# A change to a kernel

A Trainium2 kernel in raw Bass. Each change is traced through the code before it is run; then its result is given, and at the end why.

## The inputs

From the reference program:

~~~python
D_MODEL = 1024
BATCH = 1
SEQ = 256
DEPTH = 2
N_A = DEPTH // 2
N_B = DEPTH - N_A
N_META = 16
A_EXPAND = 128
A_HEADS = D_MODEL // A_EXPAND
A_DV = D_MODEL // A_HEADS
A_CHUNK = 64
B_HEADS = 16
B_HDIM = D_MODEL // B_HEADS
Q_BLOCK = 128
FG_BIAS_INIT = 2.0
D_FF = ((8 * D_MODEL // 3 + 63) // 64) * 64
CONV_W = 3
EPS = 1e-6
N_MIXERS = 2
N_GDN_LAYERS = (DEPTH + N_MIXERS - 1) // N_MIXERS
N_MLA_LAYERS = DEPTH // N_MIXERS
GDN_HEADS = 8
GDN_HEAD_DIM = 128
GDN_KEY_DIM = GDN_HEADS * GDN_HEAD_DIM
GDN_VALUE_DIM = GDN_HEADS * GDN_HEAD_DIM
GDN_CONV = 4
GDN_CHUNK = 64
GDN_IN = 2 * GDN_KEY_DIM + 2 * GDN_VALUE_DIM + 2 * GDN_HEADS
MLA_HEADS = 8
MLA_NOPE = 128
MLA_ROPE = 64
MLA_V = 128
MLA_Q_RANK = 384
MLA_KV_RANK = 256
MLA_IN = MLA_Q_RANK + MLA_KV_RANK + MLA_ROPE
ROPE_THETA = 10000.0
D_FF_2 = ((8 * D_MODEL + 3 * 256 - 1) // (3 * 256)) * 256
N_MOD = 6
_drawn_inputs = setup_inputs
def setup_inputs(seed=0):
    out = dict(first_inputs(seed))
    for name, value in second_inputs(seed + 1).items():
        if name != "x":
            out[name + "_2"] = value
    return out
def setup_inputs(seed=0):
    import zlib
    import numpy as np
    out = dict(_drawn_inputs(seed))
    spreads = {}
    factors = {'ada_b_2': 4.253,
     'norm_mix_g_2': 7.288,
     'norm_ffn_g_2': 5.751,
     'gdn_norm_g_2': 8.0,
     'mla_q_norm_g_2': 8.0,
     'mla_kv_norm_g_2': 8.0,
     'mla_w_uq_2': 2.704}
    for name, (base, spread) in spreads.items():
        noise = np.random.default_rng([zlib.crc32(name.encode()), seed]).standard_normal(out[name].shape)
        drawn = base * np.exp(spread * noise) if base else spread * noise
        out[name] = __import__('jax').numpy.asarray(drawn.astype(out[name].dtype))
    for name, factor in factors.items():
        out[name] = (out[name] * factor).astype(out[name].dtype)
    return out
~~~

## The kernel

This version passes the check below. Parts that the changes do not touch are left out, as marked.

~~~python
from contextlib import ExitStack
import concourse.bass as bass
from concourse import mybir
F32 = mybir.dt.float32
F32R = mybir.dt.float32r
ALU = mybir.AluOpType
ACT = mybir.ActivationFunctionType
AX = mybir.AxisListType
P = 128
D = 1024
KD = D // P
META = 16
SEQ = 256
T1 = META + SEQ
HEADS = 8
FOX_HEADS = 16
FF_TILES = 22
HALF_FF = FF_TILES // 2
CONV_LEAD = 2
EPS = 1e-6
# ... lines 21 to 62 left out
        self.sem = ctx.enter_context(nc.semaphore(name))
        self.base = 0
    def at(self, n):
        return self.base + n
    def passed(self, n):
        self.base += n
def fused_model(nc, w, params_d, consts_d, hT_d, c_d, pos_d, out_d):
    with ExitStack() as ctx:
# ... lines 71 to 85 left out
        bank = [ctx.enter_context(nc.psum_tensor(f"bank{i}", [P, 512], F32)) for i in range(8)]
        sigs = {}
        def sig(name):
            if name not in sigs:
                sigs[name] = Signal(ctx, nc, name)
            return sigs[name]
        def par(name, i=0, n=1, p0=0, p1=P):
            if isinstance(i, int):
                return params[p0:p1, PCOL[name] + i:PCOL[name] + i + n]
            return params[p0:p1, bass.ds(i + PCOL[name], n)]
        def con(name, c0=0, n=None, p0=0, p1=P):
            n = dict(CONSTS)[name] - c0 if n is None else n
            return consts[p0:p1, CCOL[name] + c0:CCOL[name] + c0 + n]
        ident, ones = con("ident"), con("ones")
# ... lines 100 to 104 left out
        starts, at = {}, 0
# ... lines 106 to 114 left out
        def each(eng, lo, hi, body, head=2):
# ... lines 116 to 170 left out
                step(r, r % SLOTS, r // SLOTS)
# ... lines 172 to 178 stand in the diff
                    if halves:
# ... lines 180 to 258 left out
                def tensor(pe):
                    def step(r, s, turn):
# ... lines 261 to 270 left out
                        for t in range(tiles):
                            o = where(r, s, t)[:, 0:width]
                            for k in range(k_tiles):
                                b = slice((t * k_tiles + k) * P, (t * k_tiles + k + 1) * P)
                                xk = k0 + k
                                begin = xk == 0
                                end = xk == (FF_TILES if halves else k_tiles) - 1
# ... lines 278 to 284 stand in the diff
                                                 stop=end)
# ... lines 286 to 368 left out
        def copy_out(name, tiles, dst, tile0, width, func=ACT.Copy, scale=1.0):
# ... lines 370 to 516 left out
                    def norm(k):
                        dve.wait_ge(ready.sem, ready.at(k + 1))
                        dve.wait_ge(gated.sem, gated.at(k + 1))
                        dve.scalar_tensor_tensor(work[:, k, 0:width], work[:, k, 0:width], gain(k), head_sq[:, k, :],
                                                 ALU.mult, ALU.mult).then_inc(normed.sem, 1)
# ... lines 522 to 704 left out
                def tile_taken(eng, event):
                    eng.wait_ge(copied_out.sem, copied_out.at(turn[event] + 1))
# ... lines 707 to 1018 left out
                closing[tile("gate", 0)] = starts["fox_gate"][0]
                opening = {tile(x, 2 * g): starts[f"fox_{x}{g}"][0] for x in "qkv" for g in range(4)}
                opening[tile("gate", 0)] = starts["fox_gate"][0]
# ... lines 1022 to 1040 left out
                def tile_taken(eng, event):
                    if event in split_at:
                        eng.wait_ge(made_low.sem, made_low.at(split_at[event] + 1))
                    else:
                        eng.wait_ge(copied_out.sem, copied_out.at(copies[event] + 1))
# ... lines 1046 to 1066 left out
                            if event == tile("gate", 0):
# ... lines 1068 to 1279 left out
                            tile_taken(act, tile("gate", 0))
# ... lines 1281 to 1294 left out
                    pool.tensor_tensor(pick[:, :], con("ident", 0, FOX_HEADS), con("ident", 32, FOX_HEADS),
                                       ALU.add).then_inc(mask_made.sem, 1)
# ... lines 1297 to 1337 left out
                self.passed = passed
# ... lines 1339 to 1344 stand in the diff
                T = g.rearrange("p h (x c) -> p (h x) c", x=2)
                room = lambda i, p0=0, p1=40: g[p0:p1, i, :]
                kbe, kdec = work[:, :, 0:P], work[:, :, P:2 * P]
                v1, S1 = kbe, kdec
                ring = [std[:, 0:SEQ], rstd[:, 0:SEQ]]
                rows = sbuf(scope, "gate_rows", [P, SEQ])
# ... lines 1351 to 1355 left out
                LoT = sbuf(scope, "lo_t", [P, 2, 4, C])
                late_q = sbuf(scope, "late_queries", [P, H, C])
                G, B, R, BR = 0, 32, 64, 96
                grown, beta, lean = (tok[:, :, i:i + H] for i in (G, B, R))
                half_done, tapped, conved, g_made = sig("gdn_half_done"), sig("tapped"), sig("conved"), sig("gates_made")
                silued, k_sq, ss_done = sig("silued"), sig("k_squared"), sig("k_sq_summed")
# ... lines 1362 to 1383 stand in the diff
                closes = lambda x, m: x == "ab" or m % 2 == 1
# ... lines 1385 to 1389 left out
                def at(pos, kind, *args):
                    plan.append((round(pos, 3), len(plan), kind, args))
# ... lines 1392 to 1396 left out
                        at(i + 0.65, "hi", item_of_tile(*t))
                    if closes(*t):
                        at(i + 0.7, "lo", item_of_tile(*t), 0)
                        at(i + 1.25, "lo", item_of_tile(*t), 1)
                at(0.6, "read", "ab", 0)
                at(0.75, "gates")
                for m in range(H):
# ... lines 1404 to 1416 stand in the diff
                    at(max(16.6 + 0.25 * h, 18.3 if h == H - 1 else 0), "silu", "q", h)
                    at(17.7 + 0.4 * h, "score", h)
                    at(17.85 + 0.4 * h, "attn", h)
                    taken = max(17.6 + h, 18.1 + 0.4 * h)
# ... lines 1421 to 1444 stand in the diff
                    slot_before |= {a: mine[i - 1] if i else None for i, a in enumerate(mine)}
# ... lines 1446 to 1450 left out
                def tile_taken(eng, x, m):
                    if x == "ab":
                        eng.wait_ge(d_step.sem, d_step.at(1))
                    elif x == "g":
                        eng.wait_ge(g_made.sem, g_made.at(m + 1))
                    else:
                        eng.wait_ge(conved.sem, conved.at(3 * conv_at[x, m] + 3))
                def left(t, s, side):
                    return t.rearrange("p u (b two s) -> p (u b) two s", two=2, s=s)[:, :, side, :]
# ... lines 1460 to 1466 left out
                def tensor(pe):
                    def product_half(x, m, half):
                        r, i = item_of_tile(x, m), turn[x, m]
                        s, t = r % SLOTS, m % 2
# ... lines 1471 to 1479 stand in the diff
                                pe.wait_ge(entry.split.sem, entry.split.at(k_ + 1))
                            pe.matmul(o, w_hi[:, s, w_], x_hi[:, k_, :], start=k_ == 0, stop=False)
# ... lines 1482 to 1497 left out
                    def spread_rows(h):
                        if h == 0:
# ... lines 1500 to 1519 stand in the diff
                            pe.wait_ge(lt_made.sem, lt_made.at(h))
# ... lines 1521 to 1530 left out
                    def level_a(u, l):
                        pe.wait_ge(lo_made.sem, lo_made.at(nth["mask", (u, l)] + 1))
# ... lines 1533 to 1540 stand in the diff
                        last.then_inc(a_done.sem, 1)
                    def level_b(u, l):
# ... lines 1543 to 1556 stand in the diff
                            pe.wait_ge(kt_out.sem, kt_out.at(3 * H))
                        else:
                            pe.wait_ge(vt_out.sem, vt_out.at(2 * m))
                        for x in range(2):
                            last = pe.transpose(bank[3][:, x * P:(x + 1) * P], v[:, m, x * C:(x + 1) * C], ident)
                        last.then_inc(v_turned.sem, 1)
# ... lines 1563 to 1570 stand in the diff
                            c = slice(x * C, (x + 1) * C)
# ... lines 1572 to 1578 stand in the diff
                            pe.matmul(bank[4 + u][:, a * SEQ:a * SEQ + P], TT[:, 2 * h, :], v[:, h, 0:C], start=True,
# ... lines 1580 to 1582 left out
                        last.then_inc(r1.sem, 1)
# ... lines 1584 to 1598 left out
                    def outputs(u):
# ... lines 1600 to 1605 left out
                        for a in range(2):
                            h = 2 * u + a
                            o = bank[2][:, a * SEQ:(a + 1) * SEQ]
                            pe.matmul(o[:, 0:C], LT[:, 2 * h, :], k[:, h, 0:C], start=True, stop=True)
                            pe.matmul(o[:, C:2 * C], S1[:, h, :], late_q[:, h, :], start=True, stop=False)
# ... lines 1611 to 1627 stand in the diff
                            steps_[kind](*args)
                def flat(t, u):
                    return t[:, 4 * u:4 * u + 4, :].rearrange("p n c -> p (n c)")
                def vector(dve):
                    def read(x, m):
# ... lines 1633 to 1643 stand in the diff
                                if tap == 2:
# ... lines 1645 to 1663 left out
                            dve.tensor_tensor_scan(rows[G:G + H, c], con("ones", p1=H), room(3, 0, H)[:, c], 0.0, ALU.mult,
                                                   ALU.add).then_inc(d_step.sem, 1)
# ... lines 1666 to 1670 left out
                    def take_tok():
                        dve.wait_ge(rows_turned.sem, rows_turned.at(1))
                        dve.tensor_copy(tok[:, :, :], bank[2][:, 0:2 * P].rearrange("p (x c) -> p x c",
                                                                                   x=2)).then_inc(tok_made.sem, 1)
                        dve.wait_ge(tok_made.sem, tok_made.at(1))
                        dve.tensor_tensor(lean[:, :, :], tok[:, :, R:R + H], tok[:, :, G:G + H],
                                          ALU.subtract).then_inc(tok_made.sem, 1)
                        dve.wait_ge(a_step.sem, a_step.at(8))
# ... lines 1679 to 1693 stand in the diff
                    def attn(h):
                        dve.wait_ge(aq_done.sem, aq_done.at(h + 1))
                        dve.wait_ge(kt_out.sem, kt_out.at(3 * h + 3))
                        dve.tensor_tensor(k[:, h, :], bank[2][:, 0:SEQ], v[:, h, :], ALU.mult).then_inc(attned.sem, 1)
                        dve.tensor_tensor(late_q[:, h, :], late_q[:, h, :], q[:, h, C:2 * C], ALU.mult).then_inc(q_dec.sem, 1)
# ... lines 1699 to 1709 stand in the diff
                            "p (a c) -> p a c", a=2)).then_inc(r2_out.sem, 1)
                    def recur3(u):
                        dve.wait_ge(r3.sem, r3.at(u + 1))
                        dve.tensor_copy(v1[:, 2 * u:2 * u + 2, :], bank[4 + u][:, SEQ:SEQ + 2 * P].rearrange(
# ... lines 1714 to 1728 stand in the diff
                        dve.wait_ge(hi_split.sem, r + 1)
                        if half:
                            dve.wait_ge(lo_half.sem, lo_half.at(r - LEAD - first + 1))
                        last = dve.tensor_tensor(w_lo[:, r % SLOTS, c], raw[:, r % SLOTS, c],
                                                 w_hi[:, r % SLOTS, c].bitcast(F32), ALU.subtract)
                        last.then_inc((lo_split if half else lo_half).sem, 1)
                    dve.memset(norm_eps[:, :], EPS * P * EPS)
# ... lines 1736 to 1742 stand in the diff
                lo_half = sig("lo_half_split")
                def scalar(act):
                    def read(x, m):
# ... lines 1746 to 1755 stand in the diff
                        column = ("qkv".index(x) * H + m) * 4 + 3
                        act.activation({"k": k, "q": q, "v": v}[x][:, m, :], o, ACT.Copy,
                                       scale=par("gdn_conv", column)).then_inc(tapped.sem, 1)
# ... lines 1759 to 1770 left out
                    def roots():
                        act.wait_ge(ss_done.sem, ss_done.at(H))
                        act.wait_ge(d_step.sem, d_step.at(7))
                        act.activation(room(4, B, B + H), bank[3][B:B + H, 0:SEQ], ACT.Ln,
                                       bias=eps_col[B:B + H, 0:1]).then_inc(a_step.sem, 1)
                        act.wait_ge(d_step.sem, d_step.at(9))
                        act.activation(rows[BR:BR + H, :], room(5, B, B + H), ACT.Exp).then_inc(a_step.sem, 1)
                    def take_tok():
                        act.wait_ge(tok_made.sem, tok_made.at(1))
                        act.activation(beta[:, :, :], tok[:, :, B:B + H], ACT.Exp).then_inc(a_step.sem, 1)
# ... lines 1781 to 1804 stand in the diff
                            wait_b(act, *slot_before[u, l])
                        act.activation(LoT[:, u // 2, :, :], bank[4 + u][:, :].rearrange("p (n c) -> p n c", n=4),
                                       ACT.Copy).then_inc(lot_out.sem, 1)
                    def turn_v(m):
# ... lines 1809 to 1818 left out
                    def square_q(u):
                        act.wait_ge(r3.sem, r3.at(u + 1))
                        act.activation(flat(TT, u).rearrange("p (a t) -> p a t", a=2), q[:, 2 * u:2 * u + 2, :], ACT.Square,
                                       scale=float(P * EPS ** 0.5)).then_inc(q_sq.sem, 1)
                    def outputs(u):
                        act.wait_ge(o_done.sem, o_done.at(u + 1))
# ... lines 1825 to 1847 stand in the diff
                    act.wait_ge(conved.sem, conved.at(3 * len(conv_at)))
                    act.wait_ge(g_made.sem, g_made.at(H))
                    act.sem_inc(item_out.sem, len(names))
                def gpsimd(pool):
                    def square(m):
# ... lines 1853 to 1856 left out
                    def first_level(u):
                        n = slice(4 * u, 4 * u + 4)
                        pool.wait_ge(lt_made.sem, lt_made.at(2 * u + 2))
                        pool.tensor_tensor(TT[:, n, :], LT[:, n, :], con("levels", 0, P).unsqueeze(1).broadcast_to([P, 4, P]),
                                           ALU.mult).then_inc(tt_first.sem, 1)
                        pool.wait_ge(tt_first.sem, tt_first.at(2 * u + 1))
                        pool.tensor_tensor(TT[:, n, :], ident.unsqueeze(1).broadcast_to([P, 4, P]), TT[:, n, :],
                                           ALU.subtract).then_inc(tt_first.sem, 1)
                    def mask(u, l):
                        if slot_before[u, l]:
                            wait_a(pool, *slot_before[u, l])
# ... lines 1868 to 1883 stand in the diff
                def passed():
                    entry.passed()
# ... lines 1886 to 1899 stand in the diff
# ... lines 1900 to 1914 left out
        with ExitStack() as outer:
# ... lines 1916 to 1929 stand in the diff
            k_nope = sbuf(outer, "k_nope", [P, 2 * HEADS, SEQ])
            q_mla = sbuf(outer, "q_mla", [P, HEADS + HEADS // 2, SEQ])
# ... lines 1932 to 2012 left out
def attention(nc, sbuf, sig, bank, name, n_heads, dv, chunks, logits, v_tok, out, con, ident, row_add=None):
# ... lines 2014 to 2019 left out
    pt_off, at = {}, 0
# ... lines 2021 to 2178 left out
    tiles = [(part, t) for part, n in parts for t in range(n)]
# ... lines 2180 to 2253 left out
    def put(name, v, at=0):
# ... lines 2255 to 2287 left out
    row, col = np.arange(P)[:, None], np.arange(P)[None, :]
# ... lines 2289 to 2293 left out
    levels = [(row // (2 * s) == col // (2 * s)) & (row % (2 * s) < s) & (col % (2 * s) >= s)
              for s in (1, 2, 4, 8, 16, 32, 64)]
# ... lines 2296 to 2320 left out
~~~

## The check

Each version is built for the chip and then run in the instruction-level simulator with its race detector on. The run must end, and the outputs must be finite and agree with the reference within bounds. A version can fail by a data race, a semaphore race, a deadlock, NaN or inf, wrong values, a read of memory that it has not written, or a refusal by the build. The simulator fills memory that was never written with NaN and refuses most reads of bytes that still belong to an earlier tile.

## Change 1, to the kernel above

~~~diff
--- before.py
+++ after.py
@@ -172,7 +172,7 @@
         class Product:
             def __init__(self, name, tiles, k_tiles, x_hi, x_lo, cols, act_out=None, dve_out=None, pool_out=None,
                          halves=False, signals=(), dve_late=None, act_late=None, entry=None, sums=None,
-                         sqrt_next=False, room=None, room_free=None, room_ready=None, squares=None, x_ready=None, x_step=1):
+                         sqrt_next=False, room=None, room_free=None, room_ready=None, squares=None, x_ready=None, x_step=1, x_pair=1):
                 first, n, blocks = starts[name]
                 width = cols[1] - cols[0]
                 def where(r, s, t):
@@ -278,7 +278,7 @@
                                 if entry and isinstance(r, int) and r == first and t == 0:
                                     pe.wait_ge(entry.split.sem, entry.split.at(k + 1))
                                 if x_ready and isinstance(r, int) and r <= first + 1:
-                                    pe.wait_ge(x_ready.sem, x_ready.at(x_step * (xk + 1)))
+                                    pe.wait_ge(x_ready.sem, x_ready.at(x_step * (xk // x_pair + 1)))
                                 pe.matmul(o, w_hi[:, s, b], x_hi[:, xk, cols[0]:cols[1]], start=begin, stop=False)
                                 pe.matmul(o, w_hi[:, s, b], x_lo[:, xk, cols[0]:cols[1]], start=False, stop=False)
                                 last = pe.matmul(o, w_lo[:, s, b], x_hi[:, xk, cols[0]:cols[1]], start=False,
@@ -1339,6 +1339,7 @@
         class Gdn:
             def __init__(self, scope, qkvg, both, entry, x_hi, x_lo):
                 H, C, groups, levels = HEADS, P, 4, 7
+                GATES_HELD = 4
                 q, k, v, g = (qkvg[:, i * H:(i + 1) * H, :] for i in range(4))
                 LT, TT = both[:, 0, :, :], both[:, 1, :, :]
                 decay = lambda h: v[:, h, :].rearrange("p (x c) -> p x c", x=2)
@@ -1362,22 +1363,24 @@
                 a_step, d_step, p_step = sig("gdn_act"), sig("gdn_dve"), sig("gdn_pool")
                 rows_turned, tok_made = sig("rows_turned"), sig("tok_made")
                 spread, kb_made, decayed = sig("spread"), sig("kb_made"), sig("pair_decayed")
-                br_spread = sig("beta_spread")
+                arg_made, k_turned = sig("decay_arg"), sig("k_turned")
                 kt_out, paired, lt_made = sig("k_taken"), sig("paired"), sig("lt_made")
                 tt_first, t_turned, t_first = sig("tt_first"), sig("t_turned"), sig("t_first")
                 lo_made, a_done, lot_out = sig("level_masked"), sig("lo_t_done"), sig("lo_t_out")
-                b_done, t_new, tt_new = sig("delta_done"), sig("t_updated"), sig("tt_updated")
+                b_done, t_new, tt_turned, tt_out = sig("delta_done"), sig("t_updated"), sig("tt_turned"), sig("tt_out")
                 v_turned, vt_out, aq_done, attned, q_dec = (sig("v_turned"), sig("v_taken"), sig("attn_paired"),
                                                             sig("attn_made"), sig("q_decayed"))
                 r1, r1_out, r2, r2_out, r3, r3_out = (sig(n) for n in ("u0_w1", "u0_w1_out", "state_done", "state_out",
                                                                        "v1_done", "v1_out"))
                 o_done, o_out, q_sq, o_summed = sig("o_done"), sig("o_out"), sig("q_squared"), sig("o_summed")
+                g_silued = sig("gates_silued")
                 logged, ready, gated, normed = sig("head_logged"), sig("head_rstd"), sig("head_gated"), sig("head_normed")
                 high, o_split = sig("gdn_x_high"), sig("gdn_x_split")
-                self.split = o_split
+                self.split, self.rooted = o_split, ready
                 names = ["gdn_ab"] + [f"gdn_{x}{m}" for x in "kqvg" for m in range(4)]
                 first = starts["gdn_ab"][0]
                 final = first + len(names) - 1
+                banks = lambda i: bank[(0, 1, 4, 5, 6, 7)[i % 6] if i <= H else i % 2]
                 tiles = [("ab", 0)] + [(x, m) for x in "kqvg" for m in range(H)]
                 turn = {t: i for i, t in enumerate(tiles)}
                 item_of_tile = lambda x, m: first if x == "ab" else starts[f"gdn_{x}{m // 2}"][0]
@@ -1404,13 +1407,13 @@
                     at(1.6 + m, "read", "k", m)
                     at(2.2 + m, "silu", "k", m)
                     at(2.25 + m, "square", m)
-                    at(2.8 + m, "sum_k", m)
+                    at(4.3 + 6 * m / 7, "sum_k", m)
                     at(9.6 + m, "read", "q", m)
                 at(9.85, "roots")
                 at(11.6, "turn_rows")
                 at(11.7, "tok")
                 for h in range(H):
-                    s = 12.1 + 0.5 * h
+                    s = 12.4 + 0.5 * h
                     at(s, "spread", h)
                     at(s + 1.0, "pair", h)
                     at(s + 1.1, "couple", h)
@@ -1421,24 +1424,36 @@
                     at(taken, "read", "v", h)
                     at(taken + 0.7, "silu", "v", h)
                     at(taken + 1.6, "turn_v", h)
-                    at(max(25.6 + h, 26.3 + h // 2), "read", "g", h)
+                    at(25.6 + h, "read", "g", h)
+                    at(max(30.8 + 0.25 * h, 25.8 + h), "gate", h)
                 for u in range(groups):
-                    at(13.8 + u, "first", u)
-                    at(15.1 + u, "turn_t", u)
+                    at(14.1 + u, "first", u)
+                    at(14.9 + u, "turn_t", u)
                     for l in range(1, levels):
-                        s = 16.1 + u + 2 * (l - 1)
-                        at(s - 0.95, "mask", u, l)
+                        s = 15.4 + u + 1.5 * (l - 1)
+                        at(s - 0.45, "mask", u, l)
                         at(s, "a", u, l)
                         at(s + 0.1, "lot", u, l)
-                        at(s + 1.0, "b", u, l)
-                        at(s + 1.1, "update", u, l)
-                    for n, kind in enumerate(("r1", "r2", "r3", "o", "sum", "norm", "split")):
-                        at(28.1 + u + n, kind, u)
+                        at(s + 0.5, "b", u, l)
+                        at(s + 0.6, "update", u, l)
+                        if l < levels - 1:
+                            at(s + 1.0, "turn_tt", u, l)
+                    s = 15.4 + u + 8.5
+                    for n, kind in enumerate(("r1", "r2", "r3", "o", "sum")):
+                        at(s + 0.5 * n, kind, u)
+                    at(s + 2.1, "root", u)
+                    at(29.2, "power", u)
+                    at(29.3, "norm", u)
+                    at(33.0 + 0.1 * u, "split", u)
+                at(29.4, "silu_g")
                 events = [(kind, args) for _, _, kind, args in sorted(plan)]
                 nth, seen = {}, {}
                 for kind, args in events:
                     nth[kind, args] = seen[kind] = seen.get(kind, -1) + 1
-                t_nth = {args: i for i, args in enumerate(a for kd, a in events if kd == "update" and a[1] < levels - 1)}
+                tile_before = {}
+                for i, t in enumerate(tiles):
+                    same = [e for e in tiles[:i] if banks(turn[e]) is banks(i)]
+                    tile_before[t] = same[-1] if same else None
                 slot_before = {}
                 for u in range(groups):
                     mine = [a for kd, a in events if kd == "a" and a[0] // 2 == u // 2]
@@ -1471,9 +1486,9 @@
                         if half == 0:
                             if opens(x, m):
                                 pe.wait_ge(lo_split.sem, r + 1)
-                            if i >= 2:
-                                tile_taken(pe, *tiles[i - 2])
-                        o = bank[i % 2][:, 0:SEQ]
+                            if tile_before[x, m]:
+                                tile_taken(pe, *tile_before[x, m])
+                        o = banks(i)[:, 0:SEQ]
                         for k_ in range(KD // 2 * half, KD // 2 * (half + 1)):
                             w_ = slice((t * KD + k_) * P, (t * KD + k_ + 1) * P)
                             if i == 0:
@@ -1500,20 +1515,15 @@
                             pe.wait_ge(tok_made.sem, tok_made.at(1))
                         else:
                             pe.wait_ge(kb_made.sem, kb_made.at(h))
-                            pe.wait_ge(decayed.sem, decayed.at(2 * h))
+                            pe.wait_ge(arg_made.sem, arg_made.at(2 * h))
                             pe.wait_ge(kt_out.sem, kt_out.at(3 * h))
-                        pe.matmul(bank[3][:, 0:SEQ], con("ident", BR + h, 1).broadcast_to([P, P]), rows[:, :],
-                                  start=True, stop=True)
-                        pe.matmul(bank[3][:, SEQ:SEQ + C], con("ident", G + h, 1).broadcast_to([P, P]), rows[:, C:2 * C],
-                                  start=True, stop=True).then_inc(br_spread.sem, 1)
+                        for n, row in enumerate((BR, G)):
+                            last = pe.matmul(bank[3][:, n * SEQ:(n + 1) * SEQ], con("ident", row + h, 1).broadcast_to([P, P]),
+                                             rows[:, :], start=True, stop=True)
+                        last.then_inc(spread.sem, 1)
                         for x in range(2):
-                            pe.transpose(bank[2][:, (2 + x) * P:(3 + x) * P], k[:, h, x * C:(x + 1) * C], ident)
-                        pe.matmul(bank[2][:, 0:SEQ], con("ident", G + h, 1).broadcast_to([P, P]), rows[:, :], start=True,
-                                  stop=False, skip_group_check=True)
-                        for x in range(2):
-                            last = pe.matmul(bank[2][:, x * C:(x + 1) * C], ident, con("causal_kq"), start=False, stop=True,
-                                             skip_group_check=True)
-                        last.then_inc(spread.sem, 1)
+                            last = pe.transpose(bank[2][:, x * P:(x + 1) * P], k[:, h, x * C:(x + 1) * C], ident)
+                        last.then_inc(k_turned.sem, 1)
                     def pair(h):
                         pe.wait_ge(kb_made.sem, kb_made.at(h + 1))
                         if h % 2:
@@ -1533,8 +1543,7 @@
                         if l == 1:
                             pe.wait_ge(t_first.sem, t_first.at(u + 1))
                         else:
-                            pe.wait_ge(t_new.sem, t_new.at(t_nth[u, l - 1] + 1))
-                            pe.wait_ge(tt_new.sem, tt_new.at(nth["update", (u, l - 1)] + 1))
+                            pe.wait_ge(tt_out.sem, tt_out.at(nth["turn_tt", (u, l - 1)] + 1))
                         for n in range(4):
                             last = pe.matmul(bank[4 + u][:, n * P:(n + 1) * P], Lo[:, u // 2, n, :], T[:, 4 * u + n, :],
                                              start=True, stop=True)
@@ -1543,14 +1552,18 @@
                         s = 1 << l
                         half = lambda t, side: t.rearrange("p (b two s) -> p b two s", two=2, s=s)[:, :, side, :]
                         pe.wait_ge(lot_out.sem, lot_out.at(nth["lot", (u, l)] + 1))
-                        if l < levels - 1:
-                            for n in range(4):
-                                pe.matmul(bank[4 + u][:, n * 64:(n + 1) * 64], TT[:, 4 * u + n, :],
-                                          half(LoT[:, u // 2, n, :], 0), start=True, stop=True)
                         for n in range(4):
-                            last = pe.matmul(bank[4 + u][:, SEQ + n * 64:SEQ + (n + 1) * 64], LoT[:, u // 2, n, :],
-                                             half(TT[:, 4 * u + n, :], 1), start=True, stop=True)
+                            if l < levels - 1:
+                                w_, x_ = TT[:, 4 * u + n, :], half(LoT[:, u // 2, n, :], 0)
+                            else:
+                                w_, x_ = LoT[:, u // 2, n, :], half(TT[:, 4 * u + n, :], 1)
+                            last = pe.matmul(bank[4 + u][:, n * 64:(n + 1) * 64], w_, x_, start=True, stop=True)
                         last.then_inc(b_done.sem, 1)
+                    def turn_tt(u, l):
+                        pe.wait_ge(t_new.sem, t_new.at(nth["update", (u, l)] + 1))
+                        for n in range(4):
+                            last = pe.transpose(bank[4 + u][:, n * P:(n + 1) * P], T[:, 4 * u + n, :], ident)
+                        last.then_inc(tt_turned.sem, 1)
                     def turn_v(m):
                         pe.wait_ge(silued.sem, silued.at(silu_at["v", m] + 1))
                         if m == 0:
@@ -1563,8 +1576,7 @@
                     def score(h):
                         pe.wait_ge(silued.sem, silued.at(silu_at["q", h] + 1))
                         if h == 0:
-                            pe.wait_ge(kb_made.sem, kb_made.at(H))
-                            pe.wait_ge(decayed.sem, decayed.at(2 * H))
+                            pe.wait_ge(kt_out.sem, kt_out.at(3 * H))
                         else:
                             pe.wait_ge(attned.sem, attned.at(h))
                         for x in range(2):
@@ -1572,7 +1584,7 @@
                             last = pe.matmul(bank[2][:, c], k[:, h, c], q[:, h, c], start=True, stop=True)
                         last.then_inc(aq_done.sem, 1)
                     def recur1(u):
-                        pe.wait_ge(tt_new.sem, tt_new.at(nth["update", (u, levels - 1)] + 1))
+                        pe.wait_ge(t_new.sem, t_new.at(nth["update", (u, levels - 1)] + 1))
                         pe.wait_ge(vt_out.sem, vt_out.at(4 * u + 4))
                         for a in range(2):
                             h = 2 * u + a
@@ -1611,17 +1623,17 @@
                             last = pe.matmul(o[:, C:2 * C], v1[:, h, :], k[:, h, C:2 * C], start=False, stop=True)
                         last.then_inc(o_done.sem, 1)
                     def sum_o(u):
-                        pe.wait_ge(o_out.sem, o_out.at(2 * u + 2))
-                        pe.wait_ge(q_sq.sem, q_sq.at(u + 1))
                         if u == 0:
                             pe.wait_ge(vt_out.sem, vt_out.at(2 * H))
                         else:
                             pe.wait_ge(logged.sem, logged.at(u))
-                        pe.matmul(bank[3][:, :], ones, flat(LT, u), start=True, stop=False)
-                        pe.matmul(bank[3][:, :], ones, flat(TT, u), start=False, stop=True).then_inc(o_summed.sem, 1)
+                        pe.wait_ge(q_sq.sem, q_sq.at(u + 1))
+                        pe.matmul(bank[3][:, :], ones, flat(TT, u), start=True, stop=False)
+                        pe.wait_ge(o_out.sem, o_out.at(2 * u + 2))
+                        pe.matmul(bank[3][:, :], ones, flat(LT, u), start=False, stop=True).then_inc(o_summed.sem, 1)
                     entry.pe(pe)
                     steps_ = {"tile": product_half, "sum_k": sum_k, "turn_rows": turn_rows, "spread": spread_rows,
-                              "pair": pair, "turn_t": turn_t, "a": level_a, "b": level_b, "turn_v": turn_v, "score": score,
+                              "pair": pair, "turn_t": turn_t, "turn_tt": turn_tt, "a": level_a, "b": level_b, "turn_v": turn_v, "score": score,
                               "r1": recur1, "r2": recur2, "r3": recur3, "o": outputs, "sum": sum_o}
                     for kind, args in events:
                         if kind in steps_:
@@ -1633,11 +1645,11 @@
                         if x == "ab":
                             tile_ready(dve, x, m)
                             dve.wait_ge(p_step.sem, p_step.at(5))
-                            dve.tensor_scalar(room(0), bank[0][0:40, 0:SEQ], coef[0:40, 1:2], par("dt_bias", p1=40),
+                            dve.tensor_scalar(room(0), banks(0)[0:40, 0:SEQ], coef[0:40, 1:2], par("dt_bias", p1=40),
                                               ALU.mult, ALU.add).then_inc(d_step.sem, 1)
                         if x in "kqv":
                             n = conv_at[x, m]
-                            d, o = {"k": k, "q": q, "v": v}[x][:, m, :], bank[turn[x, m] % 2]
+                            d, o = {"k": k, "q": q, "v": v}[x][:, m, :], banks(turn[x, m])
                             column = ("qkv".index(x) * H + m) * 4
                             for tap in (2, 1, 0):
                                 back = 3 - tap
@@ -1679,15 +1691,20 @@
                         dve.tensor_tensor(grown[:, :, :], grown[:, :, :], tok[:, :, BR:BR + H],
                                           ALU.mult).then_inc(tok_made.sem, 1)
                     def spread_rows(h):
-                        dve.wait_ge(br_spread.sem, br_spread.at(h + 1))
+                        dve.wait_ge(spread.sem, spread.at(h + 1))
                         if h >= 2:
                             dve.wait_ge(paired.sem, paired.at(h - 1))
                         else:
                             dve.wait_ge(ss_done.sem, ss_done.at(H))
                         dve.tensor_tensor(ring[h % 2], k[:, h, :], bank[3][:, 0:SEQ], ALU.mult).then_inc(kb_made.sem, 1)
+                        for x in range(2):
+                            c = slice(x * C, (x + 1) * C)
+                            dve.scalar_tensor_tensor(v[:, h, c], bank[3][:, SEQ + x * C:SEQ + (x + 1) * C],
+                                                     lean[:, x, h:h + 1], con("causal_kq"), ALU.add,
+                                                     ALU.add).then_inc(arg_made.sem, 1)
                     def couple(h):
                         dve.wait_ge(paired.sem, paired.at(h + 1))
-                        dve.wait_ge(decayed.sem, decayed.at(2 * h + 2))
+                        dve.wait_ge(decayed.sem, decayed.at(h + 1))
                         o = bank[4 + h // 2][:, (h % 2) * SEQ:(h % 2 + 1) * SEQ]
                         dve.tensor_tensor(LT[:, 2 * h:2 * h + 2, :], o.rearrange("p (x c) -> p x c", x=2), decay(h),
                                           ALU.mult).then_inc(lt_made.sem, 1)
@@ -1699,11 +1716,10 @@
                     def update(u, l):
                         s = 1 << l
                         dve.wait_ge(b_done.sem, b_done.at(nth["b", (u, l)] + 1))
-                        o = bank[4 + u][:, :].rearrange("p (a b s) -> p a b s", a=2, s=s)
-                        for side, t, done in ((0, T, t_new), (1, TT, tt_new)):
-                            if side or l < levels - 1:
-                                d = left(t[:, 4 * u:4 * u + 4, :], s, side)
-                                dve.tensor_tensor(d, d, o[:, side, :, :], ALU.subtract).then_inc(done.sem, 1)
+                        o = bank[4 + u][:, 0:SEQ].rearrange("p (b s) -> p b s", s=s)
+                        side = int(l == levels - 1)
+                        d = left((TT if side else T)[:, 4 * u:4 * u + 4, :], s, side)
+                        dve.tensor_tensor(d, d, o, ALU.subtract).then_inc(t_new.sem, 1)
                     def recur2(u):
                         dve.wait_ge(r2.sem, r2.at(u + 1))
                         dve.tensor_copy(S1[:, 2 * u:2 * u + 2, :], bank[4 + u][:, 0:2 * P].rearrange(
@@ -1714,15 +1730,21 @@
                             "p (a c) -> p a c", a=2)).then_inc(r3_out.sem, 1)
                     def norm(u):
                         dve.wait_ge(ready.sem, ready.at(u + 1))
-                        dve.wait_ge(gated.sem, gated.at(u + 1))
                         y = k[:, 2 * u:2 * u + 2, :]
                         dve.scalar_tensor_tensor(y, y, par("gdn_norm"), flat(TT, u).rearrange("p (a t) -> p a t", a=2),
                                                  ALU.mult, ALU.mult).then_inc(normed.sem, 1)
+                    def gate(h):
+                        dve.wait_ge(normed.sem, normed.at(h // 2 + 1))
+                        if h < GATES_HELD:
+                            dve.wait_ge(g_silued.sem, g_silued.at(1))
+                        else:
+                            dve.wait_ge(g_made.sem, g_made.at(h + 1))
+                        dve.tensor_tensor(k[:, h, :], k[:, h, :], g[:, h, :], ALU.mult).then_inc(gated.sem, 1)
                     def split_x(u):
+                        n = slice(2 * u, 2 * u + 2)
                         dve.wait_ge(high.sem, high.at(u + 1))
-                        for a in range(2):
-                            dve.tensor_tensor(x_lo[:, 2 * u + a, :], k[:, 2 * u + a, :], x_hi[:, 2 * u + a, :].bitcast(F32),
-                                              ALU.subtract).then_inc(o_split.sem, 1)
+                        dve.tensor_tensor(x_lo[:, n, :], k[:, n, :], x_hi[:, n, :].bitcast(F32),
+                                          ALU.subtract).then_inc(o_split.sem, 1)
                     def low_part(r, half):
                         r, n = r + LEAD, item_of(r + LEAD)[3] * P // 2
                         c = slice(half * n, (half + 1) * n)
@@ -1736,7 +1758,7 @@
                     entry.dve(dve)
                     steps_ = {"read": read, "gates": gates, "roots": roots, "tok": take_tok, "spread": spread_rows,
                               "couple": couple, "attn": attn, "update": update, "r2": recur2, "r3": recur3, "norm": norm,
-                              "split": split_x, "lo": low_part}
+                              "gate": gate, "split": split_x, "lo": low_part}
                     for kind, args in events:
                         if kind in steps_:
                             steps_[kind](*args)
@@ -1746,10 +1768,10 @@
                         if x == "ab":
                             return
                         tile_ready(act, x, m)
-                        o = bank[turn[x, m] % 2][:, 0:SEQ]
+                        o = banks(turn[x, m])[:, 0:SEQ]
                         if x == "g":
                             wait_a(act, m // 2, levels - 1)
-                            act.activation(g[:, m, :], o, ACT.Silu).then_inc(g_made.sem, 1)
+                            act.activation(g[:, m, :], o, ACT.Copy if m < GATES_HELD else ACT.Silu).then_inc(g_made.sem, 1)
                             return
                         if x == "v":
                             act.wait_ge(attned.sem, attned.at(m + 1))
@@ -1781,24 +1803,25 @@
                         act.wait_ge(tok_made.sem, tok_made.at(2))
                         act.activation(grown[:, :, :], tok[:, :, G:G + H], ACT.Exp).then_inc(a_step.sem, 1)
                     def spread_rows(h):
-                        act.wait_ge(spread.sem, spread.at(h + 1))
+                        act.wait_ge(k_turned.sem, k_turned.at(h + 1))
                         if h == 0:
                             act.wait_ge(tok_made.sem, tok_made.at(3))
-                        for x in range(2):
-                            act.activation(v[:, h, x * C:(x + 1) * C], bank[2][:, x * C:(x + 1) * C], ACT.Exp,
-                                           bias=lean[:, x, h:h + 1]).then_inc(decayed.sem, 1)
-                        act.wait_ge(br_spread.sem, br_spread.at(h + 1))
-                        act.wait_ge(kb_made.sem, kb_made.at(h + 1))
-                        act.activation(late_q[:, h, :], bank[3][:, SEQ:SEQ + C], ACT.Exp).then_inc(kt_out.sem, 1)
-                        act.activation(kbe[:, h, :], bank[2][:, 3 * P:4 * P], ACT.Copy,
+                        act.activation(kbe[:, h, :], bank[2][:, P:2 * P], ACT.Copy,
                                        scale=grown[:, 1, h:h + 1]).then_inc(kt_out.sem, 1)
-                        act.wait_ge(decayed.sem, decayed.at(2 * h + 1))
-                        act.activation(kdec[:, h, :], bank[2][:, 2 * P:3 * P], ACT.Copy,
+                        act.wait_ge(arg_made.sem, arg_made.at(2 * h + 2))
+                        act.activation(v[:, h, :], v[:, h, :], ACT.Exp).then_inc(decayed.sem, 1)
+                        act.activation(late_q[:, h, :], bank[3][:, SEQ + C:2 * SEQ], ACT.Exp).then_inc(kt_out.sem, 1)
+                        act.wait_ge(decayed.sem, decayed.at(h + 1))
+                        act.activation(kdec[:, h, :], bank[2][:, 0:P], ACT.Copy,
                                        scale=v[:, h, C - 1:C]).then_inc(kt_out.sem, 1)
                     def turn_t(u):
                         act.wait_ge(t_turned.sem, t_turned.at(u + 1))
                         act.activation(T[:, 4 * u:4 * u + 4, :], bank[4 + u][:, :].rearrange("p (n c) -> p n c", n=4),
                                        ACT.Copy).then_inc(t_first.sem, 1)
+                    def turn_tt(u, l):
+                        act.wait_ge(tt_turned.sem, tt_turned.at(nth["turn_tt", (u, l)] + 1))
+                        act.activation(TT[:, 4 * u:4 * u + 4, :], bank[4 + u][:, :].rearrange("p (n c) -> p n c", n=4),
+                                       ACT.Copy).then_inc(tt_out.sem, 1)
                     def level_out(u, l):
                         wait_a(act, u, l)
                         if slot_before[u, l]:
@@ -1825,23 +1848,30 @@
                         o = bank[2][:, :].rearrange("p (a t) -> p a t", a=2)
                         act.activation(flat(LT, u).rearrange("p (a t) -> p a t", a=2), o, ACT.Square).then_inc(o_out.sem, 1)
                         act.activation(k[:, 2 * u:2 * u + 2, :], o, ACT.Copy).then_inc(o_out.sem, 1)
-                    def norm(u):
+                    def root(u):
                         act.wait_ge(o_summed.sem, o_summed.at(u + 1))
                         act.activation(flat(TT, u), bank[3][:, :], ACT.Ln, scale=1.0 / P,
                                        bias=norm_eps[:, 0:1]).then_inc(logged.sem, 1)
+                    def power(u):
                         act.wait_ge(logged.sem, logged.at(u + 1))
                         act.activation(flat(TT, u), flat(TT, u), ACT.Exp, scale=-0.5).then_inc(ready.sem, 1)
+                    def silu_g():
+                        act.wait_ge(g_made.sem, g_made.at(GATES_HELD))
+                        d = g[:, 0:GATES_HELD, :]
+                        act.activation(d, d, ACT.Silu).then_inc(g_silued.sem, 1)
                     def split_x(u):
-                        act.wait_ge(normed.sem, normed.at(u + 1))
+                        n = slice(2 * u, 2 * u + 2)
+                        act.wait_ge(gated.sem, gated.at(2 * u + 2))
                         act.wait_ge(item_done.sem, final + 1)
-                        act.activation(x_hi[:, 2 * u:2 * u + 2, :], k[:, 2 * u:2 * u + 2, :], ACT.Copy).then_inc(high.sem, 1)
+                        act.activation(x_hi[:, n, :], k[:, n, :], ACT.Copy).then_inc(high.sem, 1)
                     def high_part(r):
                         r = r + LEAD
                         split_hi(act, r, r % SLOTS, r // SLOTS, item_of(r)[3])
                     entry.act(act)
                     steps_ = {"read": read, "gates": gates, "silu": silu, "roots": roots, "tok": take_tok,
-                              "spread": spread_rows, "turn_t": turn_t, "lot": level_out, "turn_v": turn_v, "r1": recur1,
-                              "r3": square_q, "o": outputs, "norm": norm, "split": split_x, "hi": high_part}
+                              "spread": spread_rows, "turn_t": turn_t, "turn_tt": turn_tt, "lot": level_out, "turn_v": turn_v, "r1": recur1,
+                              "r3": square_q, "o": outputs, "root": root, "power": power,
+                              "silu_g": silu_g, "split": split_x, "hi": high_part}
                     for kind, args in events:
                         if kind in steps_:
                             steps_[kind](*args)
@@ -1868,16 +1898,11 @@
                         pool.tensor_tensor(Lo[:, u // 2, :, :], LT[:, 4 * u:4 * u + 4, :],
                                            con("levels", l * P, P).unsqueeze(1).broadcast_to([P, 4, P]),
                                            ALU.mult).then_inc(lo_made.sem, 1)
-                    def norm(u):
-                        pool.wait_ge(o_out.sem, o_out.at(2 * u + 2))
-                        pool.wait_ge(g_made.sem, g_made.at(2 * u + 2))
-                        n = slice(2 * u, 2 * u + 2)
-                        pool.tensor_tensor(k[:, n, :], k[:, n, :], g[:, n, :], ALU.mult).then_inc(gated.sem, 1)
                     for n, (d, value) in enumerate(((rows[:, :], 0.0), (coef[:, 1:2], 1.0), (one_col[:, :], 0.0),
                                                     (one_col[:, 39:40], 1.0), (coef[32:64, 1:2], -1.0))):
                         pool.memset(d, value).then_inc(p_step.sem, 1)
                         pool.wait_ge(p_step.sem, p_step.at(n + 1))
-                    steps_ = {"square": square, "first": first_level, "mask": mask, "norm": norm}
+                    steps_ = {"square": square, "first": first_level, "mask": mask}
                     for kind, args in events:
                         if kind in steps_:
                             steps_[kind](*args)
@@ -1886,14 +1911,14 @@
                     n_b = groups * (levels - 1)
                     for s_, n_ in ((half_done, 2 * H), (tapped, 3 * H), (conved, 9 * H), (g_made, H), (silued, 3 * H),
                                    (k_sq, H), (ss_done, H), (a_step, 8), (d_step, 9), (p_step, 5), (rows_turned, 1),
-                                   (tok_made, 3), (spread, H), (br_spread, H), (kb_made, H), (decayed, 2 * H),
+                                   (tok_made, 3), (spread, H), (arg_made, 2 * H), (k_turned, H), (kb_made, H), (decayed, H),
                                    (kt_out, 3 * H), (paired, H), (lt_made, H), (tt_first, 2 * groups), (t_turned, groups),
                                    (t_first, groups), (lo_made, n_b), (a_done, n_b), (lot_out, n_b), (b_done, n_b),
-                                   (t_new, n_b - groups), (tt_new, n_b), (v_turned, H), (vt_out, 2 * H), (aq_done, H),
+                                   (t_new, n_b), (tt_turned, n_b - groups), (tt_out, n_b - groups), (v_turned, H), (vt_out, 2 * H), (aq_done, H),
                                    (attned, H), (q_dec, H), (r1, groups), (r1_out, 2 * groups), (r2, groups),
                                    (r2_out, groups), (r3, groups), (r3_out, groups), (o_done, groups), (o_out, 2 * groups),
-                                   (q_sq, groups), (o_summed, groups), (logged, groups), (ready, groups), (gated, groups),
-                                   (normed, groups), (high, groups), (o_split, H), (lo_half, len(names))):
+                                   (q_sq, groups), (o_summed, groups), (logged, groups), (ready, groups), (gated, H), (g_silued, 1),
+                                   (normed, groups), (high, groups), (o_split, groups), (lo_half, len(names))):
                         s_.passed(n_)
                 self.sync, self.scalar, self.vector, self.gpsimd, self.tensor = sync, scalar, vector, gpsimd, tensor
                 self.passed = passed
@@ -1916,14 +1941,14 @@
             qkvg = sbuf(outer, "qkvg", [P, 4 * HEADS, SEQ])
             pair_room = sbuf(outer, "coupling_inverse", [P, 4 * D])
             both = pair_room[:, :].rearrange("p (a n c) -> p a n c", a=2, c=P)
-            room = pair_room[:, :].rearrange("p (s t d) -> p s t d", s=2, t=2)
+            room = qkvg[:, :, :].rearrange("p (s two t n) c -> p s two t (n c)", s=2, two=2, t=2)[:, :, 0, :, :]
             x_hi, x_lo = sbuf(outer, "x_hi_e", [P, KD, SEQ], F32R), sbuf(outer, "x_lo_e", [P, KD, SEQ], F32R)
             entry = NormEntry(lambda k: h[:, k, META:T1], KD, real, modcol(0, 1), x_hi, x_lo, x_at=0,
                               shift=modcol(0, 0), residual=(gain1(1, 3), True))
             gdn = Gdn(outer, qkvg, both, entry, x_hi, x_lo)
             run(gdn, Product("gdn_out", 2, KD, x_hi, x_lo, (0, SEQ),
                              act_out=copy_out("gdn_out", 2, work[:, :, META:T1], 0, SEQ), sqrt_next=True, room=room,
-                             room_free=starts["gdn_out"][0], room_ready=(gdn.split, HEADS), x_ready=gdn.split))
+                             room_free=starts["gdn_out"][0], room_ready=(gdn.rooted, HEADS // 2), x_ready=gdn.split, x_pair=2))
         ffn_layer(0, real, modcol(0, 4), "gu0", "dn0", (modcol(0, 2), False), 0, shift=modcol(0, 3))
         modulation_scales(1, [(1, "norm_mix")])
         with ExitStack() as outer:
~~~

### Trace

1. Hunks in order.
   - Product: `x_pair` divides the index in the `x_ready` wait.
   - Gdn names: `GATES_HELD`, `arg_made`, `k_turned`, `tt_turned`, `tt_out`, `g_silued`, and `self.rooted = ready`.
   - `banks`: tiles 0 to 8 rotate over PSUM banks 0, 1, 4, 5, 6, 7; later tiles use banks 0/1. `tile_before` follows that rotation.
   - Plan: new positions for `sum_k`, `spread`, `first`, `turn_t`, the levels, `r1` to `sum`, `root`, `power`, `norm`, `gate`, `split`.
   - Tensor: `spread_rows` uses banks 3 and 2; `level_b` makes one product; `turn_tt` is new on banks 4+u; waits change in `score`, `recur1`, `sum_o`.
   - DVE: `spread_rows` writes `v`; `couple`, `update`, `norm`, `gate`, `split_x` change.
   - ACT: `read` of g, `spread_rows`, `turn_tt`, `root`, `power`, `silu_g`, `split_x` change.
   - Pool: `norm` goes, with its waits on `o_out` and `g_made`.
   - `passed` counts change; `room` moves from `pair_room` to rows of `qkvg`.

2. `x_pair`. With `x_step=1, x_pair=2`, xk = 0, 1, 4, 7 wait for counts 1, 1, 3, 4. `split_x` now increments `o_split` once per u over rows 2u and 2u+1, 4 in all, and `passed` has `(o_split, groups)`. The counts match.

3. Bank rotation. Tiles 0..8 take banks 0,1,4,5,6,7,0,1,4; tile 9 takes 1 and tile 10 takes 0. `tile_before` gives 6→0, 7→1, 8→2, 9→7, 10→6, 11→9. Can `pair(0)` overwrite bank 4 while tile 8 (k7) is still being read? It waits for `kb_made`, and DVE makes that only after `ss_done.at(H)`, so all eight k tiles were convolved, activated and squared. Closed. What `entry` does with banks 4 to 7 lies in omitted lines.

4. `spread_rows`. PE at h waits for `kb_made.at(h)`, `arg_made.at(2h)`, `kt_out.at(3h)`. Bank 3 is read by DVE (kb and two args) and then by ACT (`late_q`), which waits for `arg_made.at(2h+2)`; DVE is strict FIFO per the Trainium skill's tensor engine page, so the two readers do not meet in the bank. Bank 2 has only ACT readers (kbe, kdec), both counted in `kt_out`. For h = 3, PE waits for 3, 6 and 9, which is exactly what heads 0..2 produce.
   - Is `lean` read by DVE with no wait after DVE wrote it? The Trainium skill's vector page says that a pointer scalar can be read stale this way. `take_tok` has `dve.wait_ge(a_step.sem, a_step.at(8))`; ACT's eighth step follows its wait for `tok_made.at(2)`, so `lean` has landed. Closed.

5. `scalar_tensor_tensor` there has one PSUM tensor (bank 3), a `[P, 1]` scalar and an SBUF mask, which is legal for VectorE. `v[:, h, :]` is then exponentiated in place after both `arg_made` increments, and `couple` waits for `decayed.at(h + 1)`, matching `(decayed, H)`.

6. Levels. `b(u,l)` writes columns 0..255 of bank 4+u; `update` views 256/s blocks, equal to 4·64/s in `left`. For l < 6 T is updated, transposed by `turn_tt` after `t_new`, copied into TT, and `a(u,l+1)` waits for `tt_out`. For l = 6 TT is updated directly. `t_new` totals 24 and `tt_out` 20, as in `passed`. Can the copy into TT overtake a read by `b(u,l)`? `t_new` follows `b_done`, so no.

7. Slot order, u = 0 and 1: a(0,1) 15.4, b(0,1) 15.9, a(1,1) 16.4, turn_tt(0,1) 16.4, lot(1,1) 16.5, b(1,1) 16.9, lot(0,2) 17.0. Each producer's position precedes its consumer's. No cycle here.

8. `room`: 32 rows split as s=2, two=2, t=2, n=4 with `two`=0 give rows 0..7 (q) and 16..23 (v), each piece 4·256 = 1024 wide, the old width. `ready` = 4 follows all `q_sq` and all recurrences that read v; `gate` touches only k and g. Closed as far as printed lines show.

9. Tail order on PE. `steps_` is walked in the sorted `events`, so positions set PE program order.
   - For u = 0, `s = 15.4 + u + 8.5` = 23.9. Then r1 23.9, r2 24.4, r3 24.9, o 25.4, sum 25.9.
   - For v, `taken = max(17.6 + h, 18.1 + 0.4 * h)`. h = 0 gives 18.1 and `turn_v` 19.7; h = 4 gives 21.6 and 23.2; h = 7 gives 24.6 and `turn_v` at 26.2.
   - `recur1(u)` waits for `vt_out.at(4u+4)`: u = 0 needs heads 0, 1; u = 3 at 26.9 needs all 8, and `turn_v(7)` at 26.2 precedes it. Those close.

10. Does `sum_o(0)` ask for more than has been issued? It keeps, now as its first lines, `if u == 0: pe.wait_ge(vt_out.sem, vt_out.at(2 * H))`, that is 16. `passed` has `(v_turned, H), (vt_out, 2 * H)`, and PE's own `turn_v(m)` waits for `vt_out.at(2 * m)`, so each head contributes two. The sixteenth count needs head 7's transposes in `turn_v(7)`.
    - PE reaches `sum` for u = 0 at 25.9, before `turn_v(7)` at 26.2. At that point only heads 0..6 have been turned (`turn_v(6)` is at 25.2), so `vt_out` can reach at most 14.
    - PE therefore stops at its wait for 16 while the only instructions that lead to 15 and 16 stand behind it in its own stream. Before the change, `sum` for u = 0 stood at 28.1 + 4 = 32.1, well after 26.2.

11. Can another engine supply the missing counts? The copies of head 7's turned v wait on `v_turned`, which PE increments in `turn_v(7)`. Nothing printed increments `vt_out` elsewhere, and the total of 16 leaves no spare. The stop holds on every schedule.

12. Remaining places, briefly. `gate(h)` follows `normed`, then `g_silued` for h < 4 or `g_made.at(h+1)`; `gated` totals 8 and `split_x` waits for 2u+2. The removed Pool multiply loses no needed ordering, since `norm` now follows `ready`, hence `o_out`. `sum_k(7)` at 10.3 comes after `square(7)` at 9.25, and `roots` at 9.85 on ACT can wait for it, because PE work up to 10.3 needs only earlier reads.

13. Weighing: the handoffs of banks, `v`, TT and `room` traced above close. The self-wait of PE in `sum_o(0)` is certain and does not depend on timing. The forecast is a deadlock, with PE waiting for `vt_out` 16 at 14.

Verdict before the run: it deadlocks (chance of passing: 4 in 100).

### Result

The version deadlocked.

~~~text
DeadlockException: Deadlock detected!
simulate(): machine quiescent with 15 timeline(s) still parked — deadlock:
  Core 0: PE waits for ACT, ACT waits for PE.
  The program has branches, so an instruction said to be still to come may never run.
  Core 0: PE is stuck at I-11790 (EventSemaphore, just before kernel.py:1631): v_taken (Sem217) is 14 and mus
~~~

## Trying a fix

Step 10 found this fault: the cut message's PE wait on `v_taken` (`vt_out`), standing at 14, is `sum_o(0)`, which wants 16 ahead of `turn_v(7)`. ACT's `root(0)` at 26.0 also precedes its likely `turn_v(7)` copies at 26.2, so both events must move past 26.2.

~~~diff
--- before.py
+++ after.py
@@ -1440,7 +1440,8 @@
                             at(s + 1.0, "turn_tt", u, l)
                     s = 15.4 + u + 8.5
-                    for n, kind in enumerate(("r1", "r2", "r3", "o", "sum")):
+                    for n, kind in enumerate(("r1", "r2", "r3", "o")):
                         at(s + 0.5 * n, kind, u)
-                    at(s + 2.1, "root", u)
+                    at(max(s + 2.0, 26.3), "sum", u)
+                    at(max(s + 2.1, 26.4), "root", u)
                     at(29.2, "power", u)
                     at(29.3, "norm", u)
~~~

With `sum(0)` at 26.3 and `root(0)` at 26.4, both engines pass `turn_v(7)` at 26.2 first, so 16 is reachable and bank 3 stays guarded. `sum(1)` at 26.9 still follows `root(0)`; later groups keep their places. No count or space changes. The remaining risk is a fault in the tail that this deadlock hid: the gates, `split_x`, the moved `room`, or left-out waits in `outputs`. Chance of passing: 82 in 100.

The patched version passed the check.

The run confirms that the new places for `sum(0)` and `root(0)` end the deadlock, and it found no other fault in the tail; the patched version was not run on a chip. The patch cures the fault and keeps the bank 3 wait. It puts these two events 0.4 later in the plan than change 1 did, still well before their places of 32.1 and 33.1 before the change. That `root(0)` had to move too rests on ACT's left-out `turn_v` body; no run tested that line alone.

## Why change 1 failed

The deciding rule, from the code and the message, is that an in-order queue cannot pass its own unmet wait. Before the change the same wait in `sum_o(0)` was safe because the plan placed `sum` for u = 0 after every `turn_v`. A chip should hang too (not run): the Trainium skill's page on hangs lists unsatisfiable semaphore waits.

The trace in hindsight. The forecast of the trace was right, and steps 9 and 10, which decided it, hold. Step 11 partly rests on left-out lines: ACT's `turn_v` body, which likely makes the `vt_out` counts, is not printed, but the printed count supports it. Step 3 leaves `entry` open, and step 12's remark that PE up to 10.3 "needs only earlier reads" depends on tile positions that are left out. The pass of the patched version, which keeps those parts, settles both doubts for the simulator.

To carry over. When a schedule table moves a step earlier on an in-order queue, recheck each count the step waits for against the positions of the producers, especially producers that stand later on that same queue.
